# A change to a kernel

A Trainium2 kernel in Tile for eight cores. Each change is traced through the code before it is run; then its result is given, and at the end why.

## The inputs

From the reference program:

~~~python
D_MODEL = 2048
BATCH = 1
SEQ = 256
DEPTH = 1
MEM_LEN = 256
HEAD_DIM = 128
CONV_WIDTH = D_MODEL // 2
ATTN_WIDTH = D_MODEL - CONV_WIDTH
N_ATTN_HEADS = ATTN_WIDTH // HEAD_DIM
CONV_KERNEL = 31
MOBA_BLOCK = 256
MOBA_TOPK = 3
MOBA_Q_CHUNK = 16
N_XATTN_HEADS = 4
XATTN_HEAD_DIM = 128
XATTN_WIDTH = N_XATTN_HEADS * XATTN_HEAD_DIM
D_FF = 5632
ROPE_THETA = 10000.0
RMS_EPS = 1e-6
LN_EPS = 1e-5
FFN_RES_SCALE = 0.5
IN_PROJ_WIDTH = 2 * CONV_WIDTH + 3 * ATTN_WIDTH
NEG_INF = -1e30
kernel_name = 'hybrid_conformer_moba_macaron_layer'
_drawn_inputs = setup_float32
def setup_float32(seed: int = 0) -> dict:
    key = jax.random.key(0)
    ks = jax.random.split(key, 26)
    L = DEPTH
    def w(k, shape, fan_in):
        return jax.random.normal(k, shape, jnp.float32) * (fan_in ** -0.5)
    def gain(k, n):
        return 1.0 + 0.05 * jax.random.normal(k, (L, n), jnp.float32)
    def small(k, shape):
        return 0.02 * jax.random.normal(k, shape, jnp.float32)
    return {
        'x': jax.random.normal(ks[0], (BATCH, SEQ, D_MODEL), jnp.float32),
        'mem': jax.random.normal(ks[1], (BATCH, MEM_LEN, D_MODEL), jnp.float32),
        'ffn1_pre_g': gain(ks[2], D_MODEL),
        'ffn1_w_gu': w(ks[3], (L, D_MODEL, 2 * D_FF), D_MODEL),
        'ffn1_w_down': w(ks[4], (L, D_FF, D_MODEL), D_FF),
        'ffn1_post_g': gain(ks[5], D_MODEL),
        'mix_pre_g': gain(ks[6], D_MODEL),
        'w_in': w(ks[7], (L, D_MODEL, IN_PROJ_WIDTH), D_MODEL),
        'conv_w_dw': w(ks[8], (L, CONV_KERNEL, CONV_WIDTH), CONV_KERNEL),
        'conv_b_dw': small(ks[9], (L, CONV_WIDTH)),
        'conv_ln_g': gain(ks[10], CONV_WIDTH),
        'conv_ln_b': small(ks[11], (L, CONV_WIDTH)),
        'w_out': w(ks[12], (L, CONV_WIDTH + ATTN_WIDTH, D_MODEL), CONV_WIDTH + ATTN_WIDTH),
        'mix_post_g': gain(ks[13], D_MODEL),
        'xattn_pre_g': gain(ks[14], D_MODEL),
        'mem_g': gain(ks[15], D_MODEL),
        'xattn_w_q': w(ks[16], (L, D_MODEL, XATTN_WIDTH), D_MODEL),
        'xattn_w_kv': w(ks[17], (L, D_MODEL, 2 * XATTN_WIDTH), D_MODEL),
        'xattn_w_o': w(ks[18], (L, XATTN_WIDTH, D_MODEL), XATTN_WIDTH),
        'xattn_post_g': gain(ks[19], D_MODEL),
        'ffn2_pre_g': gain(ks[20], D_MODEL),
        'ffn2_w_gu': w(ks[21], (L, D_MODEL, 2 * D_FF), D_MODEL),
        'ffn2_w_down': w(ks[22], (L, D_FF, D_MODEL), D_FF),
        'ffn2_post_g': gain(ks[23], D_MODEL),
    }
def setup_float32(seed=0):
    import zlib
    import numpy as np
    out = dict(_drawn_inputs(seed))
    spreads = {}
    factors = {'conv_ln_b': 4.165, 'ffn2_pre_g': 2.994, 'ffn2_post_g': 4.301}
    for name, (base, spread) in spreads.items():
        noise = np.random.default_rng([zlib.crc32(name.encode()), seed]).standard_normal(out[name].shape)
        drawn = base * np.exp(spread * noise) if base else spread * noise
        out[name] = __import__('jax').numpy.asarray(drawn.astype(out[name].dtype))
    for name, factor in factors.items():
        out[name] = (out[name] * factor).astype(out[name].dtype)
    return out
def setup_inputs():
    return {k: jnp.asarray(v).astype(jnp.bfloat16) for k, v in setup_float32(0).items()}
~~~

## The kernel

This version passes the check below.

~~~python
import numpy as np
import concourse.bass as bass
from concourse import mybir
from concourse.masks import make_identity
ALL = ("core_a", "core_b", "hbm")
P = 128
NCH = 16
FF = 704
BF = mybir.dt.bfloat16
F32 = mybir.dt.float32
AF = mybir.ActivationFunctionType
OP = mybir.AluOpType
AX = mybir.AxisListType
GROUPS = [list(range(8))]
WINDOW = 3
def input_shard_spec():
    return {
        "ffn1_w_down": (None, ALL, None),
        "ffn2_w_down": (None, ALL, None),
        "conv_w_dw": (None, None, ALL),
        "conv_b_dw": (None, ALL),
        "conv_ln_g": (None, ALL),
        "conv_ln_b": (None, ALL),
        "xattn_w_kv": (None, None, ALL),
    }
def _rope_tables():
    inv = 1.0 / (10000.0 ** (np.arange(0, 128, 2, dtype=np.float32) / np.float32(128)))
    ang = np.arange(256, dtype=np.float32)[:, None] * inv[None, :].astype(np.float32)
    c, s = np.cos(ang).T.astype(np.float32), np.sin(ang).T.astype(np.float32)
    t = np.zeros((128, 2, 256), np.float32)
    t[:64, 0], t[64:, 0] = c, c
    t[:64, 1], t[64:, 1] = s, -s
    return t
def kernel(tc, ins, outs):
    nc = tc.nc
    out = outs[0]
    PE, ACT, DVE, POOL, SP = nc.tensor, nc.scalar, nc.vector, nc.gpsimd, nc.sync
    pid = SP.partition_id()
    rope_dram = nc.inline_tensor(_rope_tables(), "rope_tables")
    SYNC = mybir.DependencyInfo(mybir.DependencyClass.Sync, mybir.DependencyReason.DATA)
    import contextlib
    with contextlib.ExitStack() as es:
        pool = es.enter_context(tc.sbuf_pool(name="per", bufs=1))
        tmp = es.enter_context(tc.sbuf_pool(name="tmp", bufs=1))
        pp = es.enter_context(tc.psum_pool(name="pp", bufs=1))
        def T(shape, dt, name, **k):
            return pool.tile(shape, dt, name=name, **k)
        def PS(shape, dt=F32, tag="big"):
            return pp.tile(shape, dt, name="ps_" + tag, tag=tag, bufs={"big": 6, "sm": 2}[tag])
        ACT.preload_act_table_set("natural_log_exp_and_others")
        loads, hold = [], []
        plan = []
        def S(t, fn):
            plan.append((t, len(plan), fn))
        def run_plan():
            for t_, i_, fn in sorted(plan, key=lambda e: e[:2]):
                print("\nSTEP", i_, t_, fn.__qualname__.split(".")[-1] if "<lambda>" not in fn.__qualname__ else fn.__code__.co_names, nc.get_next_instruction_name(), flush=True)
                fn()
            plan.clear()
        def L(dst, src, window=WINDOW):
            d = SP.dma_start(out=dst, in_=src)
            if hold:
                tc.add_manual_dep(d.ins, hold.pop().name, SYNC, reason="pace")
            if len(loads) >= window:
                tc.add_manual_dep(d.ins, loads[-window].ins.name, SYNC, reason="pace")
            loads.append(d)
        g1a = T([16, P], BF, "g1a")
        ACT.dma_start(out=g1a[:], in_=ins["ffn1_pre_g"][0].rearrange("(c p) -> c p", p=P))
        xT = T([P, NCH, 256], BF, "xT", tag="xT")
        DVE.memset(xT[:, 0, 0:1], 0.0)
        xin2 = T([P, 2, 2048], BF, "xin2", tag="xin")
        xin = [xin2[:, h, :] for h in range(2)]
        for q in range(2):
            for h in range(2):
                L(xin[h][:, q * 1024:(q + 1) * 1024], ins["x"][0, h * P:(h + 1) * P, q * 1024:(q + 1) * 1024])
        def gu_tiles(n):
            w = ins[f"ffn{n}_w_gu"][0].rearrange("k (two n) -> k two n", two=2)
            ts = []
            for c in range(NCH):
                t = T([P, 2, FF], BF, f"wgu_{n}_{c}", tag=f"wgu{c}")
                L(t[:], w[c * P:(c + 1) * P, :, bass.ds(pid * FF, FF)], WINDOW)
                ts.append(t)
            return ts
        def dn_tiles(n):
            w = ins[f"ffn{n}_w_down"][0]
            ts = [None] * 6
            for k in (4, 5, 0, 1, 2, 3):
                t = wd5 if k == 5 else T([P, 2048], BF, f"wd_{n}_{k}", tag=f"wd{k}" if n == 1 else "wkv" if k == 4 else f"win{k}")
                if k < 5:
                    for q in range(2):
                        L(t[:, q * 1024:(q + 1) * 1024], w[k * P:(k + 1) * P, q * 1024:(q + 1) * 1024], WINDOW)
                elif n == 1:
                    POOL.memset(t[0:64, :], 0.0)
                    L(t[64:128, :], w[640:704, :])
                ts[k] = t
            return ts
        wd5 = T([P, 2048], BF, "wd5")
        hT = T([P, 6, 256], BF, "hT")
        DVE.memset(hT[0:64, 5, :], 0.0)
        xo = T([32, 2048], BF, "xo", tag="U0")
        mo = T([32, 2048], BF, "mo", tag="U1")
        pid_a = ACT.partition_id()
        for h in range(2):
            ACT.dma_start(out=xo[h * 16:(h + 1) * 16, :], in_=ins["x"][0, bass.ds(pid_a * 16 + h * P, 16), :])
        ACT.dma_start(out=mo[:], in_=ins["mem"][0, bass.ds(pid_a * 32, 32), :])
        wgu1 = gu_tiles(1)
        wd1 = dn_tiles(1)
        win_d = ins["w_in"][0].rearrange("k (s n) -> k s n", s=5)
        winc = [T([P, 4, 2, P], BF, f"winc{g}", tag=f"winc{g}") for g in range(4)]
        wina = [T([P, 4, 3, P], BF, f"win{g}", tag=f"win{g}") for g in range(4)]
        def Lwin(ts, s0, s1):
            for g in range(4):
                for s in range(s0, s1):
                    L(ts[g][:, :, s - s0, :], win_d[g * 512:(g + 1) * 512, s, bass.ds(pid * P, P)].rearrange("(c p) n -> p c n", p=P), 4)
        Lwin(winc, 0, 2)
        Lwin(wina, 2, 5)
        rope = T([P, 2, 256], F32, "rope")
        S(20.0, lambda: ACT.dma_start(out=rope[:], in_=rope_dram[:, :, :]))
        wo = T([P, 2, 2048], BF, "wo")
        for s in (1, 0):
            L(wo[:, s, :], ins["w_out"][0, bass.ds(pid * P + s * 1024, P), :])
        wkv = T([P, NCH, P], BF, "wkv", tag="wkv")
        wq4, wxo = [], []
        def behind(ins):
            hold.append(ins)
        def load_kv():
            behind(mark["1", 1])
            wkv_d = ins["xattn_w_kv"][0].rearrange("(c p) n -> p c n", p=P)
            for q in range(4):
                L(wkv[:, q * 4:(q + 1) * 4, :], wkv_d[:, q * 4:(q + 1) * 4, :], 4)
        def load_q():
            behind(mark["ln", 0])
            wq4.extend(T([P, 4, 512], BF, f"wq{g}", tag=f"wd{g}") for g in range(4))
            wq_d = ins["xattn_w_q"][0].rearrange("(c p) n -> p c n", p=P)
            for g in range(4):
                for s in range(2):
                    L(wq4[g][:, 2 * s:2 * s + 2], wq_d[:, g * 4 + 2 * s:g * 4 + 2 * s + 2, :], 4)
        def load_xo():
            behind(mark["2", 0])
            wxoA = T([P, 2, 2048], BF, "wxoA", tag="xT")
            wxoB = [T([P, 2048], BF, f"wxo{q}", tag=("wqa", "wd4")[q - 2]) for q in (2, 3)]
            wxo.extend([wxoA[:, 0, :], wxoA[:, 1, :], wxoB[0], wxoB[1]])
            wxo_d = ins["xattn_w_o"][0].rearrange("(c p) n -> p c n", p=P)
            for q in range(4):
                for s in range(2):
                    L(wxo[q][:, s * 1024:(s + 1) * 1024], wxo_d[:, q, s * 1024:(s + 1) * 1024], 4)
        mark = {}
        wgu2, wd2 = [], []
        ident = T([P, P], BF, "ident")
        make_identity(nc, ident[:])
        g1 = T([P, P], BF, "g1")
        g2 = T([64, P], BF, "g2")
        vecs = ["ffn1_pre_g", "ffn1_post_g", "mix_pre_g", "mix_post_g", "xattn_pre_g", "xattn_post_g", "ffn2_pre_g", "ffn2_post_g"]
        for i, v in enumerate(vecs):
            POOL.dma_start(out=g1[i * 16:(i + 1) * 16, :], in_=ins[v][0].rearrange("(c p) -> c p", p=P))
        DVE.memset(g2[:], 0.0)
        POOL.dma_start(out=g2[0:16, :], in_=ins["mem_g"][0].rearrange("(c p) -> c p", p=P))
        POOL.dma_start(out=g2[16:47, :], in_=ins["conv_w_dw"][0])
        POOL.dma_start(out=g2[47:48, :], in_=ins["conv_b_dw"][:, :])
        POOL.dma_start(out=g2[48:49, :], in_=ins["conv_ln_g"][:, :])
        POOL.dma_start(out=g2[49:50, :], in_=ins["conv_ln_b"][:, :])
        ones_d = T([P, P], BF, "ones_d")
        DVE.memset(ones_d[:], 1.0 / 2048)
        ones_f = T([P, P], F32, "ones_f")
        DVE.memset(ones_f[:], 1.0)
        ones_8 = T([8, P], F32, "ones_8")
        DVE.memset(ones_8[:], 1.0 / 1024)
        eps_r = T([P, 1], F32, "eps_r")
        DVE.memset(eps_r[:], 1e-6)
        mask = T([P, P], BF, "mask")
        DVE.memset(mask[:], 0.0)
        POOL.affine_select(out=mask[:], in_=mask[:], pattern=[[-1, P]], compare_op=OP.is_ge, fill=-1e30, base=0, channel_multiplier=1)
        gX = T([P, NCH], F32, "gX")
        pst = PS([P, 16], BF, "sm")
        PE.transpose(pst[:], g1a[:], ident[0:16, 0:16])
        DVE.tensor_copy(gX[:], pst[:])
        def bc_tok(g, n=16):
            return g.unsqueeze(2).broadcast_to([P, NCH, n])
        def bc_chunk(r):
            return r.unsqueeze(1).broadcast_to([P, NCH, 16])
        def rows_T(rows, g, dst, q, tag="sm"):
            pt = PS([P, 4, 256], BF, tag)
            for j in range(4):
                c = q * 4 + j
                for h in range(2):
                    PE.transpose(pt[:, j, h * P:(h + 1) * P], rows[h][:, c * P:(c + 1) * P], ident[:])
            for j in range(4):
                c = q * 4 + j
                if j % 2:
                    ACT.activation(dst[:, c, :], pt[:, j, :], AF.Copy, scale=g[:, c:c + 1])
                else:
                    DVE.tensor_scalar(dst[:, c, :], pt[:, j, :], g[:, c:c + 1], None, op0=OP.mult)
        def rows_rms(rows, rB, h, t):
            def squares():
                ss = tmp.tile([P, 2], F32, name="ss", bufs=2)
                for q in range(2):
                    s = slice(q * 1024, (q + 1) * 1024)
                    junk = tmp.tile([P, 1024], BF, name="junk", tag="gl_s", bufs=2)
                    if q == 0:
                        ACT.activation(junk[:], rows[h][:, s], AF.Square, accum_out=ss[:, 0:1])
                    else:
                        DVE.scalar_tensor_tensor(junk[:], rows[h][:, s], 1.0, rows[h][:, s], op0=OP.mult, op1=OP.mult, accum_out=ss[:, 1:2])
                st = tmp.tile([P, 1], F32, name="sst", bufs=2)
                DVE.tensor_tensor(st[:], ss[:, 0:1], ss[:, 1:2], op=OP.add)
                rs = tmp.tile([P, 1], F32, name="rs1", bufs=2)
                ACT.activation(rs[:], st[:], AF.Ln, bias=eps_r[:], scale=1.0 / 2048)
                ACT.activation(rs[:], rs[:], AF.Exp, scale=-0.5)
                dg = tmp.tile([P, P], F32, name="dgr", bufs=2)
                DVE.tensor_scalar(dg[:], ident[:], rs[:], None, op0=OP.mult)
                S_[h] = dg
            def spread():
                pr = PS([P, P], F32, "sm")
                PE.matmul(pr[:], lhsT=ones_f[:], rhs=S_[h][:], start=True, stop=True)
                DVE.tensor_copy(rB[:, h * P:(h + 1) * P], pr[:])
            S_ = [None, None]
            S(t, squares)
            S(t + 6, spread)
        def sigmoid(e, g):
            ACT.activation(e, g, AF.Exp, scale=-1.0)
            ACT.activation(e, e, AF.Ln, bias=1.0)
            ACT.activation(e, e, AF.Exp, scale=-1.0)
        class GateUp:
            def __init__(self, w, rhs, rB, h):
                self.w, self.rhs, self.rB, self.h = w, rhs, rB, h
                self.banks = [PS([P, 2, 2, P]) for _ in range(3)]
                self.started = set()
                self.fin = {}
            def mm(self, j, c):
                r = self.banks[j // 2][:, j % 2]
                w = self.w
                if j < 5:
                    for u in range(2):
                        st = j // 2 not in self.started
                        self.started.add(j // 2)
                        PE.matmul(r[:, u, :], lhsT=w[c][:, u, j * P:(j + 1) * P], rhs=self.rhs(c), start=st, stop=(c == NCH - 1), skip_group_check=True)
                else:
                    assert 2 in self.started
                    for u in range(2):
                        PE.matmul(r[u * 64:(u + 1) * 64, 0, :], lhsT=w[c][:, u, 640:704], rhs=self.rhs(c), start=False, stop=(c == NCH - 1), skip_group_check=True, tile_position=(0, u * 64))
            def k_major(self, c):
                for j in (4, 0, 1, 2, 3):
                    self.mm(j, c)
            def m_major(self, c0, ts, t_end, dt=0.003):
                for i, (t, b) in enumerate(zip(ts, (2, 0, 1))):
                    for j in (2 * b, 2 * b + 1):
                        def step(j=j):
                            for c in range(0 if j == 5 else c0, NCH):
                                self.mm(j, c)
                        S(t + (j % 2) * dt / 3, step)
                    S(t + dt, lambda b=b: self.evac(b))
                    S(ts[i + 1] + dt + 0.001 if i < 2 else t_end, lambda b=b: self.fin[b]())
            def evac(self, b):
                r = self.banks[b]
                gs = tmp.tile([P, 2, 2, P], F32, name="gl_s", tag="gl_s", bufs=2)
                gc = tmp.tile([P, 2, P], F32, name="gl_g", bufs=2)
                e = tmp.tile([P, 2, P], F32, name="gl_e", bufs=2)
                cols = slice(self.h * P, (self.h + 1) * P)
                hTb = hT[:, 2 * b:2 * b + 2, cols]
                rB = self.rB
                if b < 2:
                    DVE.tensor_tensor(gs[:].rearrange("p a b t -> p (a b) t"), r[:].rearrange("p a b t -> p (a b) t"), rB.unsqueeze(1).broadcast_to([P, 4, P]), op=OP.mult)
                    DVE.tensor_scalar(gc[:], gs[:, :, 0, :], -40.0, None, op0=OP.max)
                    sigmoid(e[:], gc[:])
                    DVE.tensor_tensor(gs[:, :, 1, :], gc[:], gs[:, :, 1, :], op=OP.mult)
                    self.fin[b] = lambda: DVE.tensor_tensor(hTb, gs[:, :, 1, :], e[:], op=OP.mult)
                else:
                    DVE.tensor_tensor(gs[:, 0], r[:, 0], rB.unsqueeze(1).broadcast_to([P, 2, P]), op=OP.mult)
                    DVE.tensor_tensor(gs[:, 1, 0, :], r[:, 1, 0, :], rB, op=OP.mult)
                    DVE.tensor_scalar(gc[:, 0, :], gs[:, 0, 0, :], -40.0, None, op0=OP.max)
                    DVE.tensor_scalar(gc[64:128, 1, :], gs[0:64, 1, 0, :], -40.0, None, op0=OP.max)
                    sigmoid(e[:, 0, :], gc[:, 0, :])
                    sigmoid(e[64:128, 1, :], gc[64:128, 1, :])
                    DVE.tensor_tensor(gs[:, 0, 1, :], gc[:, 0, :], gs[:, 0, 1, :], op=OP.mult)
                    DVE.tensor_tensor(gs[64:128, 1, 1, :], gc[64:128, 1, :], gs[64:128, 1, 0, :], op=OP.mult)
                    def fin():
                        DVE.tensor_tensor(hTb[:, 0, :], gs[:, 0, 1, :], e[:, 0, :], op=OP.mult)
                        DVE.tensor_tensor(hTb[64:128, 1, :], gs[64:128, 1, 1, :], e[64:128, 1, :], op=OP.mult)
                    self.fin[b] = fin
        Y = [None, None]
        def new_Y(h, nm):
            Y[h] = T([P, 8, NCH, 16], BF, f"Y{h}_{nm}", tag=f"Y{h}")
            return Y[h]
        def evac_Y(y, m0, ps, on=None):
            o = y[:, :, m0:m0 + 4, :].rearrange("p s m t -> p m s t")
            i = ps[:].rearrange("p (m s t) -> p m s t", m=4, s=8)
            if on == "dve" or on is None and m0 % 8 == 0:
                DVE.tensor_copy(o, i)
            else:
                ACT.copy(o, i)
        def down(w, hT, h, y, t, nm, tag="big", on=None, t_last=None, order=(4, 5, 0, 1, 2, 3)):
            def group(q, ks):
                for j in range(4):
                    m = q * 4 + j
                    for k in ks:
                        PE.matmul(pd[q][:, j * P:(j + 1) * P], lhsT=w[k][:, m * P:(m + 1) * P], rhs=hT[:, k, h * P:(h + 1) * P],
                                  start=(j == 0 and k == order[0]), stop=(k == order[-1]), skip_group_check=True)
            pd = [None] * 4
            def early(q):
                if q == 0:
                    new_Y(h, nm)
                pd[q] = PS([P, 512], F32, tag)
                group(q, order[:4])
            def whole(q):
                pd[q] = PS([P, 512], F32, tag)
                group(q, order)
            def ev(q):
                evac_Y(y(), q * 4, pd[q], "dve" if t_last and q == 3 else on)
            S(t, lambda: early(0))
            S(t + 1.0, lambda: early(1))
            S(t + 2.1, lambda: group(0, order[4:]))
            S(t + 2.101, lambda: ev(0))
            S(t + 2.6, lambda: group(1, order[4:]))
            S(t + 2.601, lambda: ev(1))
            S(t + 3.2, lambda: whole(2))
            S(t + 3.201, lambda: ev(2))
            S(t_last or t + 4.8, lambda: whole(3))
            S((t_last or t + 4.8) + 0.001, lambda: ev(3))
        def reduce_scatter(h, y, nm):
            R = T([P, NCH, 16], BF, f"R{h}_{nm}", tag=f"R{h}")
            with tc.collective(replica_groups=GROUPS, shared_outs=[R[:].rearrange("p c t -> p (c t)")], shared_ins=[y[:].rearrange("p s c t -> p s (c t)")], sems=1, stream=f"s{h}") as cc:
                src, dst = y[:].rearrange("p s c t -> p s (c t)"), R[:].rearrange("p c t -> p (c t)")
                inc = cc.remote_dma_broadcast_einops(dst, src, remote_sem=cc.sems[0], reduce="R p S n -> S p n", op=OP.add)
                cc.wait_inc(cc.sems[0], inc, acquire=[dst], acquire_for_writing=[src])
            return R
        def all_gather(h, u, nm, rv=None):
            U = T([P, 8, NCH, 16], BF, f"U{h}_{nm}", tag=f"U{h}")
            dst, src = U[:].rearrange("p r c t -> p r (c t)"), u[:].rearrange("p c t -> p (c t)")
            if rv is None:
                with tc.collective(replica_groups=GROUPS, shared_outs=[dst], sems=1, stream=f"s{h}") as cc:
                    inc = cc.remote_dma_broadcast_einops(dst, src, remote_sem=cc.sems[0], repeat="R p n -> S p R n")
                    cc.wait_inc(cc.sems[0], inc, acquire=[dst])
                return U
            rB = T([P, 8, 16], F32, f"rB{h}_{nm}", tag=f"rB{h}")
            with tc.collective(replica_groups=GROUPS, shared_outs=[dst, rB[:]], sems=2, stream=f"s{h}") as cc:
                inc = cc.remote_dma_broadcast_einops(dst, src, remote_sem=cc.sems[0], repeat="R p n -> S p R n")
                inc2 = cc.remote_dma_broadcast_einops(rB[:], rv[:], remote_sem=cc.sems[1], repeat="R p n -> S p R n")
                cc.wait_inc(cc.sems[0], inc, acquire=[dst])
                cc.wait_inc(cc.sems[1], inc2, acquire=[rB[:]])
            return U, rB[:].rearrange("p r t -> p (r t)")
        class Stats:
            def __init__(self, h):
                self.h = h
            def squares(self, v):
                self.sq = tmp.tile([P, NCH, 16], BF, name=f"st_sq{self.h}")
                return ACT.activation(self.sq[:], v, AF.Square).ins
            def sums(self):
                self.ps = PS([P, 16], F32, "sm")
                for c in range(NCH):
                    PE.matmul(self.ps[:], lhsT=ones_d[:], rhs=self.sq[:, c, :], start=(c == 0), stop=(c == NCH - 1))
            def rsqrt(self):
                self.sums()
                r = tmp.tile([P, 16], F32, name=f"st_r{self.h}", bufs=2)
                ACT.activation(r[:], self.ps[:], AF.Ln, bias=eps_r[:])
                ACT.activation(r[:], r[:], AF.Exp, scale=-0.5)
                self.r = r
        def post_norm(y, gname, hprev, nm, h, t, done, pre=None):
            st = Stats(h)
            def first():
                mark[nm, h] = st.squares(y())
                st.t1 = tmp.tile([P, NCH, 16], F32, name=f"pn_t1{h}", tag=f"wa{h}")
                DVE.tensor_tensor(st.t1[:], y(), bc_tok(GV[gname]), op=OP.mult)
            def last():
                hn = T([P, NCH, 16], F32, f"hres{h}_{nm}", tag=f"hres{h}_{'ab'[ord(nm) % 2]}")
                t2 = tmp.tile([P, NCH, 16], F32, name=f"pn_t2{h}", tag=f"wb{h}")
                DVE.tensor_tensor(t2[:], st.t1[:], bc_chunk(st.r[:]), op=OP.mult)
                DVE.tensor_tensor(hn[:], t2[:], hprev(), op=OP.add)
                u = None
                if pre is not None:
                    u = tmp.tile([P, NCH, 16], BF, name=f"pr_u{h}")
                    DVE.tensor_tensor(u[:], hn[:], bc_tok(GV[pre]), op=OP.mult)
                done(hn, u)
            S(t, first)
            S(t + 0.5, st.rsqrt)
            S(t + 1.2, last)
        def pre_scale(v, h, t, done):
            st = Stats(h)
            S(t, lambda: st.squares(v()))
            def scale():
                st.rsqrt()
                done(st.r)
            S(t + 0.5, scale)
        rBx = T([P, 256], F32, "rBx", tag="rB_rows")
        for q in range(4):
            S(1 + q, lambda q=q: rows_T(xin, gX, xT, q, "big" if q < 2 else "sm"))
        for h in range(2):
            rows_rms(xin, rBx, h, 9.0 + h)
        gA = GateUp(wgu1, lambda c: xT[:, c, 0:P], rBx[:, 0:P], 0)
        gB = GateUp(wgu1, lambda c: xT[:, c, P:256], rBx[:, P:256], 1)
        tk = 7.3
        def K(g, c):
            nonlocal tk
            S(tk, lambda: g.k_major(c))
            tk += 0.66
        nb = 0
        for c in range(12):
            K(gA, c)
            if c % 3 != 2:
                K(gB, nb)
                nb += 1
        for c in range(nb, 11):
            K(gB, c)
        gA.m_major(12, (23.6, 25.5, 26.6), 27.704)
        gB.m_major(11, (27.7, 29.7, 37.5), 38.3)
        gT = T([P, 8, NCH], F32, "gT")
        g2T = T([P, 64], F32, "g2T")
        GV = {v: gT[:, i, :] for i, v in enumerate(vecs)}
        GV["mem_g"] = g2T[:, 0:16]
        conv_b, ln_g, ln_b = g2T[:, 47:48], g2T[:, 48:49], g2T[:, 49:50]
        diag = T([P, 31, P], BF, "diag")
        def gains():
            pst = PS([P, P], BF, "sm")
            PE.transpose(pst[:], g1[:], ident[:])
            DVE.tensor_copy(gT[:].rearrange("p a b -> p (a b)"), pst[:])
            for i in (1, 7):
                DVE.tensor_scalar(gT[:, i, :], gT[:, i, :], 0.5, None, op0=OP.mult)
            pst = PS([P, 64], BF, "sm")
            PE.transpose(pst[:], g2[:], ident[0:64, 0:64])
            DVE.tensor_copy(g2T[:], pst[:])
        S(17, gains)
        def diags():
            for k in range(31):
                DVE.tensor_scalar(diag[:, k, :], ident[:], g2T[:, 16 + k:17 + k], None, op0=OP.mult)
        S(18.5, diags)
        h0 = [T([P, NCH, 16], F32, f"h0_{h}", tag=f"hres{h}_a") for h in range(2)]
        def own_rows():
            pt = PS([P, NCH, 32], BF, "sm")
            for c in range(NCH):
                PE.transpose(pt[:, c, :], xo[:, c * P:(c + 1) * P], ident[0:32, 0:32])
            for h in range(2):
                DVE.tensor_copy(h0[h][:], pt[:, :, h * 16:(h + 1) * 16])
        S(38.7, own_rows)
        h1, h2, h3 = [None, None], [None, None], [None, None]
        U1, U2 = [None, None], [None, None]
        Rs = [None, None]
        uu, rr_ = [None, None], [None, None]
        def ffn_down(w, hT, h, t, tag, nm, t_last=None):
            down(w, hT, h, lambda: Y[h], t, nm, tag, "act" if tag == "sm" else None, t_last)
            def rs():
                Rs[h] = reduce_scatter(h, Y[h], nm)
            S(t_last + 0.5 if t_last else t + 6.6, rs)
        def into_mixer(h, t):
            def done(hn, u):
                h1[h], uu[h] = hn, u
            post_norm(lambda: Rs[h][:], "ffn1_post_g", lambda: h0[h][:], "1", h, t, done, "mix_pre_g")
            def ag(r):
                U1[h] = all_gather(h, uu[h], "m", r)
            pre_scale(lambda: h1[h][:], h, t + 2.0, ag)
        ffn_down(wd1, hT, 0, 31.0, "sm", "f1")
        ffn_down(wd1, hT, 1, 38.8, "big", "f1", 46.5)
        S(47.0, lambda: L(wd5[64:128, :], ins["ffn2_w_down"][0, 640:704, :]))
        into_mixer(0, 45.0)
        into_mixer(1, 59.4)
        ybuf = T([P, 30 + 256], BF, "ybuf")
        DVE.memset(ybuf[:, 0:30], 0.0)
        kT = T([P, 256], BF, "kT")
        qT = T([P, 256], BF, "qT")
        Vn = T([P, 2, P], BF, "Vn")
        scale = float(P) ** -0.5
        mixT = [T([P, 2, P], BF, f"mixT{h}") for h in range(2)]
        MIX = ("wc0", "wc8", "glu", "wq0", "cv0", "cv1", "wq8", "co", "cs", "sh", "wq12", "rope", "sc", "sm", "n1", "sm2", "pT", "n2", "val", "wo1", "n3", "wo2", "rs")
        def mixer(h, t):
            t = dict(zip(MIX, t))
            t0 = h * P
            c_ = {}
            def ht(shape, dt, name, tag=None):
                c_[name] = tmp.tile(shape, dt, name=f"{name}{h}", tag=f"{tag or name}{h}")
                return c_[name]
            def win_conv(c0):
                if c0 == 0:
                    c_["psG"] = PS([P, 2, P])
                for c in range(c0, c0 + 8):
                    for s in (1, 0):
                        PE.matmul(c_["psG"][:, s, :], lhsT=winc[c // 4][:, c % 4, s, :], rhs=U1[h][0][:, :, c, :], start=(c == 0 and s == 1), stop=(c == NCH - 1), skip_group_check=True)
            def win_qkv(c0, n=8):
                if c0 == 0:
                    c_["psA"] = PS([P, 3, P])
                for c in range(c0, c0 + n):
                    for s in (0, 1, 2):
                        PE.matmul(c_["psA"][:, s, :], lhsT=wina[c // 4][:, c % 4, s, :], rhs=U1[h][0][:, :, c, :], start=(c == 0 and s == 0), stop=(c == NCH - 1), skip_group_check=True)
            def conv_glu():
                rB = U1[h][1]
                gs = ht([P, 2, P], F32, "cv_s", "wa")
                DVE.tensor_tensor(gs[:], c_["psG"][:], rB.unsqueeze(1).broadcast_to([P, 2, P]), op=OP.mult)
                gc = ht([P, P], F32, "cv_g")
                DVE.tensor_scalar(gc[:], gs[:, 1, :], -40.0, None, op0=OP.max)
                sigmoid(gc[:], gc[:])
                rr = ht([P, 2, P], F32, "rr", "wb")
                DVE.tensor_tensor(rr[:], rope[:, :, t0:t0 + P], rB.unsqueeze(1).broadcast_to([P, 2, P]), op=OP.mult)
            def conv_in():
                DVE.tensor_tensor(ybuf[:, 30 + t0:30 + t0 + P], c_["cv_g"][:], c_["cv_s"][:, 0, :], op=OP.mult)
            def conv(k0, k1):
                if k0 == 0:
                    c_["pc"] = PS([P, P])
                for k in range(k0, k1):
                    PE.matmul(c_["pc"][:], lhsT=diag[:, k, :], rhs=ybuf[:, t0 + k:t0 + k + P], start=(k == 0), stop=(k == 30))
            def roping():
                psA, rr = c_["psA"], c_["rr"]
                m1 = ht([P, 2, P], F32, "rp1", "wc")
                DVE.tensor_tensor(m1[:], psA[:, 0:2, :], rr[:, 0:1, :].broadcast_to([P, 2, P]), op=OP.mult)
                m2 = ht([P, 2, P], F32, "rp2")
                for a, b in ((0, 64), (64, 0)):
                    DVE.tensor_tensor(m2[a:a + 64], psA[b:b + 64, 0:2, :], rr[b:b + 64, 1:2, :].broadcast_to([64, 2, P]), op=OP.mult)
                DVE.tensor_tensor(qT[:, t0:t0 + P], m1[:, 0, :], m2[:, 0, :], op=OP.add)
                DVE.tensor_tensor(kT[:, t0:t0 + P], m1[:, 1, :], m2[:, 1, :], op=OP.add)
                DVE.tensor_tensor(ht([P, P], BF, "vT")[:], psA[:, 2, :], U1[h][1], op=OP.mult)
            def conv_out():
                yc = ht([P, 2, P], F32, "yc")
                ACT.activation(yc[:, 1, :], c_["pc"][:], AF.Square, bias=conv_b)
                ACT.activation(yc[:, 0, :], c_["pc"][:], AF.Identity, bias=conv_b)
            nk = (h + 1) * P
            def scores():
                c_["pS"] = PS([P, nk])
                PE.matmul(c_["pS"][:], lhsT=qT[:, t0:t0 + P], rhs=kT[:, 0:nk], start=True, stop=False, skip_group_check=True)
                PE.matmul(c_["pS"][:, t0:t0 + P], lhsT=ident[:], rhs=mask[:], start=False, stop=True, skip_group_check=True)
            def turn_v():
                c_["pv"] = PS([P, P], BF, "sm")
                PE.transpose(c_["pv"][:], c_["vT"][:], ident[:])
                ACT.copy(Vn[:, h, :], c_["pv"][:])
            def conv_stats():
                c_["pstat"] = PS([1, 256], F32)
                PE.matmul(c_["pstat"][:], lhsT=ones_f[:, 0:1], rhs=c_["yc"][:].rearrange("p a b -> p (a b)"), start=True, stop=True)
            def share_stats():
                stl = T([1, 256], F32, f"stl{h}")
                ACT.copy(stl[:], c_["pstat"][:])
                c_["ST"] = ST = T([8, 256], F32, f"ST{h}")
                with tc.collective(replica_groups=GROUPS, shared_outs=[ST[:]], sems=1, stream=f"s{h}") as cc:
                    inc = cc.remote_dma_broadcast_einops(ST[:], stl[:], remote_sem=cc.sems[0], repeat="R p n -> S (R p) n")
                    cc.wait_inc(cc.sems[0], inc, acquire=[ST[:]])
            def softmax():
                pS = c_["pS"]
                mx = ht([P, 1], F32, "mx")
                DVE.reduce_max(mx[:], pS[:], axis=AX.X)
                nb = ht([P, 1], F32, "nb")
                DVE.tensor_scalar(nb[:], mx[:], -scale, None, op0=OP.mult)
                ACT.activation(ht([P, nk], F32, "prb", "wb")[:], pS[:], AF.Exp, bias=nb[:], scale=scale, accum_out=ht([P, 1], F32, "sm_")[:])
            def softmax2():
                rc = ht([P, 1], F32, "rc")
                DVE.reciprocal(rc[:], c_["sm_"][:])
                DVE.tensor_scalar(ht([P, nk], BF, "pnb")[:], c_["prb"][:], rc[:], None, op0=OP.mult)
            def probs_T():
                c_["pT"] = pT = PS([P, 2, P], BF, "sm")
                for b in range(h + 1):
                    PE.transpose(pT[:, b, :], c_["pnb"][:, b * P:(b + 1) * P], ident[:])
                DVE.tensor_copy(ht([P, 2, P], BF, "pTs")[:, 0:h + 1, :], pT[:, 0:h + 1, :])
            def values():
                pO = PS([P, P])
                for b in range(h + 1):
                    PE.matmul(pO[:], lhsT=Vn[:, b, :], rhs=c_["pTs"][:, b, :], start=(b == 0), stop=(b == h))
                ACT.copy(mixT[h][:, 1, :], pO[:])
            def norm():
                pM = PS([P, 2, P], F32, "sm")
                PE.matmul(pM[:].rearrange("p a b -> p (a b)"), lhsT=ones_8[:], rhs=c_["ST"][:], start=True, stop=True)
                mu2 = ht([P, P], F32, "mu2")
                mark["ln", h] = ACT.activation(mu2[:], pM[:, 0, :], AF.Square).ins
                xc = ht([P, P], F32, "lnxc", "wc")
                DVE.tensor_tensor(xc[:], c_["yc"][:, 0, :], pM[:, 0, :], op=OP.subtract)
                var = ht([P, P], F32, "lnvar")
                DVE.scalar_tensor_tensor(var[:], mu2[:], -1.0, pM[:, 1, :], op0=OP.mult, op1=OP.add)
                DVE.tensor_scalar(var[:], var[:], 0.0, 1e-5, op0=OP.max, op1=OP.add)
                ACT.activation(var[:], var[:], AF.Ln)
                ACT.activation(var[:], var[:], AF.Exp, scale=-0.5)
                DVE.tensor_scalar(xc[:], xc[:], ln_g, None, op0=OP.mult)
            def norm2():
                xc, var = c_["lnxc"], c_["lnvar"]
                DVE.tensor_tensor(xc[:], xc[:], var[:], op=OP.mult)
                DVE.tensor_scalar(xc[:], xc[:], ln_b, -40.0, op0=OP.add, op1=OP.max)
                sigmoid(var[:], xc[:])
            def norm3():
                DVE.tensor_tensor(mixT[h][:, 0, :], c_["lnxc"][:], c_["lnvar"][:], op=OP.mult)
            pw = [None] * 4
            def wout(q, ss):
                if 1 in ss:
                    if q == 0:
                        new_Y(h, "m")
                    pw[q] = PS([P, 512])
                for s in ss:
                    for j in range(4):
                        m = q * 4 + j
                        PE.matmul(pw[q][:, j * P:(j + 1) * P], lhsT=wo[:, s, m * P:(m + 1) * P], rhs=mixT[h][:, s, :], start=(j == 0 and s == 1), stop=(s == 0), skip_group_check=True)
            def rs():
                Rs[h] = reduce_scatter(h, Y[h], "m")
            S(t["wc0"], lambda: win_conv(0))
            S(t["wc8"], lambda: win_conv(8))
            S(t["wq0"], lambda: win_qkv(0))
            S(t["glu"], conv_glu)
            S(t["glu"] + 0.001, conv_in)
            S(t["cv0"], lambda: conv(0, 16))
            S(t["cv1"], lambda: conv(16, 31))
            S(t["wq8"], lambda: win_qkv(8, 4))
            S(t["co"], conv_out)
            S(t["cs"], conv_stats)
            S(t["sh"], share_stats)
            S(t["wq12"], lambda: win_qkv(12, 4))
            S(t["rope"], roping)
            S(t["sc"], scores)
            S(t["sc"] + 0.001, turn_v)
            S(t["sm"], softmax)
            S(t["n1"], norm)
            S(t["sm2"], softmax2)
            S(t["pT"], probs_T)
            S(t["n2"], norm2)
            S(t["val"], values)
            for q in range(2):
                S(t["wo1"] + q * 0.2, lambda q=q: wout(q, (1,)))
            S(t["n3"], norm3)
            for q in range(2):
                S(t["wo2"] + q * 0.2, lambda q=q: wout(q, (0,)))
                S(t["wo2"] + q * 0.2 + 0.01, lambda q=q: evac_Y(Y[h], q * 4, pw[q]))
            for q in range(2, 4):
                S(t["wo2"] + 0.1 + q * 0.2, lambda q=q: wout(q, (1, 0)))
                S(t["wo2"] + 0.1 + q * 0.2 + 0.01, lambda q=q: evac_Y(Y[h], q * 4, pw[q]))
            S(t["rs"], rs)
        MT = T([P, 8, NCH, 32], BF, "MT", tag="xin")
        KV = T([P, 8, 256], BF, "KV")
        Vx = T([P, 2, 4, P], BF, "Vx")
        mT = T([P, NCH, 32], BF, "mT")
        def memory(t, tkv, tvt):
            c_ = {}
            def squares():
                c_["ss"] = ss = tmp.tile([32, 1], F32, name="mss")
                junk = tmp.tile([P, 1024], BF, name="junk", tag="gl_s", bufs=2)
                c_["sb"] = sb = tmp.tile([32, 1], F32, name="msb")
                ACT.activation(junk[0:32, :], mo[:, 0:1024], AF.Square, accum_out=ss[:])
                junk = tmp.tile([P, 1024], BF, name="junk", tag="gl_s", bufs=2)
                DVE.scalar_tensor_tensor(junk[0:32, :], mo[:, 1024:2048], 1.0, mo[:, 1024:2048], op0=OP.mult, op1=OP.mult, accum_out=sb[:])
                DVE.tensor_tensor(ss[:], ss[:], sb[:], op=OP.add)
                ACT.activation(ss[:], ss[:], AF.Ln, bias=eps_r[0:32, :], scale=1.0 / 2048)
                ACT.activation(ss[:], ss[:], AF.Exp, scale=-0.5)
                DVE.tensor_scalar(mo[:, 0:1024], mo[:, 0:1024], ss[:], None, op0=OP.mult)
                ACT.activation(mo[:, 1024:2048], mo[:, 1024:2048], AF.Copy, scale=ss[:])
            def turn():
                pt = PS([P, NCH, 32], BF, "sm")
                for c in range(NCH):
                    PE.transpose(pt[:, c, :], mo[:, c * P:(c + 1) * P], ident[0:32, 0:32])
                DVE.tensor_tensor(mT[:], pt[:], GV["mem_g"].unsqueeze(2).broadcast_to([P, NCH, 32]), op=OP.mult)
                dst, src = MT[:].rearrange("p r c t -> p r (c t)"), mT[:].rearrange("p c t -> p (c t)")
                with tc.collective(replica_groups=GROUPS, shared_outs=[dst], sems=1, stream="k") as cc:
                    inc = cc.remote_dma_broadcast_einops(dst, src, remote_sem=cc.sems[0], repeat="R p n -> S p R n")
                    cc.wait_inc(cc.sems[0], inc, acquire=[dst])
            def kv(c0, n):
                if c0 == 0:
                    c_["psk"] = PS([P, 256], F32)
                psk = c_["psk"]
                for c in range(c0, c0 + n):
                    PE.matmul(psk[:], lhsT=wkv[:, c, :], rhs=MT[:, :, c, :], start=(c == 0), stop=(c == NCH - 1))
            def kv_out():
                psk = c_["psk"]
                kvo = T([P, 256], BF, "kvo")
                DVE.tensor_copy(kvo[:], psk[:])
                with tc.collective(replica_groups=GROUPS, shared_outs=[KV[:]], sems=1, stream="k") as cc:
                    inc = cc.remote_dma_broadcast_einops(KV[:], kvo[:], remote_sem=cc.sems[0], repeat="R p n -> S p R n")
                    cc.wait_inc(cc.sems[0], inc, acquire=[KV[:]])
            def vt():
                for mb in range(2):
                    pv = PS([P, 4, P], BF, "sm")
                    for a in range(4):
                        PE.transpose(pv[:, a, :], KV[:, 4 + a, mb * P:(mb + 1) * P], ident[:])
                    DVE.tensor_copy(Vx[:, mb], pv[:])
            S(t, squares)
            S(t + 31.6, turn)
            for t, c0, n in tkv:
                S(t, lambda c0=c0, n=n: kv(c0, n))
            S(t + 0.001, kv_out)
            S(tvt, vt)
        def xattn(h, t):
            c_ = {}
            def ht(shape, dt, name, tag=None):
                c_[name] = tmp.tile(shape, dt, name=f"{name}{h}", tag=f"{tag or name}{h}")
                return c_[name]
            def done(hn, u):
                h2[h], uu[h] = hn, u
            def setr(r):
                rr_[h] = r
            post_norm(lambda: Rs[h][:], "mix_post_g", lambda: h1[h][:], "2", h, t, done, "xattn_pre_g")
            pre_scale(lambda: h2[h][:], h, t + 1.9, setr)
            def queries(as_):
                if 0 in as_:
                    c_["pq"] = PS([P, 4, 16])
                    DVE.memset(ht([P, 4, 32], BF, "xq")[:], 0.0)
                for a in as_:
                    for c in range(NCH):
                        PE.matmul(c_["pq"][:, a, :], lhsT=wq4[c // 4][:, c % 4, a * P:(a + 1) * P], rhs=uu[h][:, c, :], start=(a == 0 and c == 0), stop=(c == NCH - 1), skip_group_check=True)
            def scores():
                q = c_["xq"]
                DVE.tensor_tensor(q[:, :, 0:16], c_["pq"][:], rr_[h][:].unsqueeze(1).broadcast_to([P, 4, 16]), op=OP.mult)
                c_["pS"] = pS = PS([P, 256])
                for a in range(4):
                    PE.matmul(pS[a * 32:(a + 1) * 32, :], lhsT=q[:, a, :], rhs=KV[:, a, :], start=True, stop=True, tile_position=(0, a * 32), skip_group_check=True)
            def softmax():
                pS = c_["pS"]
                mx = ht([P, 1], F32, "xmx")
                DVE.reduce_max(mx[:], pS[:], axis=AX.X)
                nb = ht([P, 1], F32, "xnb")
                DVE.tensor_scalar(nb[:], mx[:], -scale, None, op0=OP.mult)
                pr = ht([P, 256], F32, "xpr", "wa")
                sm = ht([P, 1], F32, "xsm")
                ACT.activation(pr[:], pS[:], AF.Exp, bias=nb[:], scale=scale, accum_out=sm[:])
            def softmax2():
                rc = ht([P, 1], F32, "xrc")
                DVE.reciprocal(rc[:], c_["xsm"][:])
                DVE.tensor_scalar(ht([P, 256], BF, "xpn")[:], c_["xpr"][:], rc[:], None, op0=OP.mult)
            def probs_T():
                pT = PS([P, 2, P], BF, "sm")
                for b in range(2):
                    PE.transpose(pT[:, b, :], c_["xpn"][:, b * P:(b + 1) * P], ident[:])
                DVE.tensor_copy(ht([P, 2, P], BF, "xpTs")[:], pT[:])
            def values():
                pO = PS([P, 4, 16], F32, "sm")
                first = True
                for a in range(4):
                    for b in range(2):
                        PE.matmul(pO[:, a, :], lhsT=Vx[:, b, a, :], rhs=c_["xpTs"][:, b, a * 32:a * 32 + 16], start=first, stop=(b == 1), skip_group_check=True)
                        first = False
                DVE.tensor_copy(ht([P, 4, 16], BF, "xo_")[:], pO[:])
            def project():
                c_["py"] = py = PS([P, NCH, 16], F32)
                first = True
                for m in range(NCH):
                    for a in range(4):
                        PE.matmul(py[:, m, :], lhsT=wxo[a][:, m * P:(m + 1) * P], rhs=c_["xo_"][:, a, :], start=first, stop=(a == 3), skip_group_check=True)
                        first = False
            def done3(hn, u):
                h3[h], uu[h] = hn, u
            def ag(r):
                U2[h] = all_gather(h, uu[h], "f2", r)
            S(t + 2.0, lambda: queries((0, 1)))
            S(t + 2.7, lambda: queries((2, 3)))
            S(t + 4.2, scores)
            S(t + 5.0, softmax)
            S(t + 5.001, softmax2)
            S(t + 6.4, probs_T)
            S(t + 7.0, values)
            S(t + 7.5, project)
            post_norm(lambda: c_["py"][:], "xattn_post_g", lambda: h2[h][:], "3", h, t + 9.3, done3, "ffn2_pre_g")
            pre_scale(lambda: h3[h][:], h, t + 11.3, ag)
        mixer(0, (51.2, 52.2, 53.4, 53.3, 55.5, 56.5, 57.6, 57.7, 58.4, 58.5, 58.9, 59.7, 61.6, 61.7, 62.0, 62.9, 63.2, 63.1, 64.0, 64.5, 65.2, 65.6, 68.0))
        mixer(1, (68.7, 69.7, 70.9, 70.8, 74.2, 77.6, 72.4, 79.0, 79.6, 79.7, 73.6, 75.6, 79.8, 80.9, 82.4, 83.5, 84.0, 84.2, 84.5, 85.0, 85.5, 86.0, 88.5))
        memory(18.0, ((61.65, 0, 4), (62.1, 4, 8), (64.8, 12, 4)), 71.0)
        xattn(0, 72.8)
        def load_ffn2():
            wgu2.extend(gu_tiles(2))
            wd2.extend(dn_tiles(2))
        S(59.41, load_kv)
        S(62.01, load_q)
        S(72.81, load_xo)
        S(72.82, load_ffn2)
        xattn(1, 93.5)
        def ffn2_up(h, t):
            c_ = {}
            def start():
                U, rB = U2[h]
                g = c_["g"] = GateUp(wgu2, lambda c: U[:, :, c, :], rB, h)
                tail.mm, tail.evac, g.fin = g.mm, g.evac, tail.fin
            tail = GateUp.__new__(GateUp)
            tail.fin = {}
            def km(c):
                if c == 0:
                    start()
                c_["g"].k_major(c)
            for c in range(8):
                S(t + c * 0.66, lambda c=c: km(c))
            tail.m_major(8, (t + 5.3, t + 7.8, t + 10.0), t + 12.5)
        of2 = T([P, 2, 2048], BF, "of2", tag="xin")
        def finish(h, t):
            c_ = {}
            def done(hn, u):
                c_["ub"] = ub = tmp.tile([P, NCH, 16], BF, name=f"pr_u{h}")
                DVE.tensor_copy(ub[:], hn[:])
            post_norm(lambda: Rs[h][:], "ffn2_post_g", lambda: h3[h][:], "4", h, t, done)
            def ag():
                c_["U"] = all_gather(h, c_["ub"], "fin")
            def back():
                c_["Uc"] = Uc = T([P, NCH, 8, 16], BF, f"Uc{h}", tag=f"Y{h}")
                DVE.tensor_copy(Uc[:], c_["U"][:].rearrange("p r c t -> p c r t"))
            def turn(q):
                c_[q] = pt = PS([P, 4, P], BF, "sm")
                for j in range(4):
                    PE.transpose(pt[:, j, :], c_["Uc"][:, q * 4 + j].rearrange("p r t -> p (r t)"), ident[:])
            def put(q):
                of, pt = of2[:, h, :], c_[q]
                if q % 2:
                    ACT.copy(of[:, q * 512:(q + 1) * 512], pt[:].rearrange("p a b -> p (a b)"))
                else:
                    DVE.tensor_copy(of[:, q * 512:(q + 1) * 512], pt[:].rearrange("p a b -> p (a b)"))
                c_["n"] = c_.get("n", 0) + 1
                if c_["n"] == 4:
                    SP.dma_start(out=out[0, h * P:(h + 1) * P, :], in_=of)
            S(t + 2.2, ag)
            S(t + 5.0, back)
            for q in range(4):
                S(t + 5.01 + q * 0.01, lambda q=q: turn(q))
                S(t + 5.011 + q * 0.01, lambda q=q: put(q))
        ffn2_up(0, 86.7)
        ffn_down(wd2, hT, 0, 100.0, "big", "f2")
        ffn2_up(1, 106.5)
        ffn_down(wd2, hT, 1, 120.0, "big", "f2")
        finish(0, 112.0)
        finish(1, 132.0)
        with tc.manual_schedule(engines={mybir.EngineType.PE, mybir.EngineType.Activation, mybir.EngineType.DVE}):
            run_plan()
~~~

## The check

Each version is built for the chip and then run in the instruction-level simulator with its race detector on. The run must end, and the outputs must be finite and agree with the reference within bounds. A version can fail by a data race, a semaphore race, a deadlock, NaN or inf, wrong values, a read of memory that it has not written, or a refusal by the build. The simulator fills memory that was never written with NaN and refuses most reads of bytes that still belong to an earlier tile. Tile gives a tile its slot at its first write; tiles of one tag take their slots in the order in which the code first writes them, while other ready work may be reordered; a deadlock over slots is found when the kernel is built.

## Change 1, to the kernel above

~~~diff
--- before.py
+++ after.py
@@ -13,6 +13,21 @@
 AX = mybir.AxisListType
 GROUPS = [list(range(8))]
 WINDOW = 3
+ORDER = (
+    1, 2, 3, 4, 9, 10, 11, 5, 12, 13, 7, 14, 15, 16, 17, 18, 19, 20, 6, 21, 22, 8, 23, 56,
+    24, 25, 158, 57, 26, 27, 28, 0, 29, 30, 31, 32, 33, 34, 36, 37, 38, 35, 40, 41, 42, 39, 44, 45,
+    46, 43, 48, 49, 50, 47, 59, 60, 61, 62, 63, 64, 65, 66, 67, 68, 52, 53, 54, 51, 69, 55, 58, 70,
+    71, 72, 82, 83, 74, 84, 76, 73, 77, 85, 86, 159, 78, 92, 93, 79, 75, 94, 81, 99, 103, 95, 96, 80,
+    87, 97, 98, 183, 100, 104, 88, 89, 101, 105, 102, 106, 90, 107, 160, 109, 91, 108, 110, 161, 112, 111, 162, 115,
+    113, 114, 116, 118, 120, 122, 119, 117, 121, 125, 123, 184, 163, 126, 127, 124, 128, 129, 132, 164, 136, 130, 165, 166,
+    137, 131, 185, 133, 138, 134, 167, 168, 169, 170, 171, 140, 172, 173, 174, 142, 135, 175, 176, 139, 177, 178, 141, 179,
+    143, 145, 146, 147, 186, 144, 180, 181, 182, 148, 149, 151, 153, 152, 155, 205, 206, 156, 207, 208, 209, 210, 150, 154,
+    157, 187, 188, 211, 212, 213, 214, 189, 190, 217, 218, 221, 215, 222, 219, 191, 192, 223, 193, 194, 220, 216, 225, 195,
+    196, 197, 224, 198, 199, 200, 201, 226, 227, 202, 203, 204, 228, 229, 230, 231, 232, 233, 236, 237, 238, 239, 240, 241,
+    234, 242, 243, 235, 267, 244, 245, 248, 249, 252, 246, 250, 247, 253, 254, 251, 255, 268, 269, 256, 257, 258, 259, 260,
+    261, 262, 263, 264, 265, 270, 271, 272, 274, 275, 273, 276, 277, 278, 279, 266, 280, 281, 282, 283, 284, 285, 286, 287,
+    288, 289, 291, 292, 290,
+)
 def input_shard_spec():
     return {
         "ffn1_w_down": (None, ALL, None),
@@ -53,7 +68,7 @@
         def S(t, fn):
             plan.append((t, len(plan), fn))
         def run_plan():
-            for t_, i_, fn in sorted(plan, key=lambda e: e[:2]):
+            for t_, i_, fn in (plan[k] for k in ORDER):
                 print("\nSTEP", i_, t_, fn.__qualname__.split(".")[-1] if "<lambda>" not in fn.__qualname__ else fn.__code__.co_names, nc.get_next_instruction_name(), flush=True)
                 fn()
             plan.clear()
~~~

### Trace

1. The diff, hunk by hunk.
 - Hunk 1 adds the tuple `ORDER`, 293 step numbers. It touches no buffer itself.
 - Hunk 2 replaces `sorted(plan, key=lambda e: e[:2])` with `(plan[k] for k in ORDER)`. The order in which step bodies are traced changes, and with it the instruction order on PE, ACT and DVE, which are listed in `tc.manual_schedule(engines={...})`. Affected: PSUM tags "big" (6) and "sm" (2), tmp tags such as `gl_s`, `gl_e`, `wa0`, `wb0`, and collectives. No shapes change.

2. Numbering of `plan`, counted from the `S` calls.
 - 0 rope, 1-4 `rows_T`, 5-8 `rows_rms`, 9-31 `K`, 32-43 `gA.m_major`, 44-55 `gB.m_major`.
 - 56 gains, 57 diags, 58 own_rows, 59-69 down h0, 70-80 down h1, 81 the wd5 load, 82-86 and 87-91 `into_mixer`.
 - 92-124 and 125-157 `mixer`, 33 steps each. 158-164 memory. 165-182 `xattn(0)`, 18 steps. 183-186 loads. 187-204 `xattn(1)`.
 - 205-224 `ffn2_up(0)`, 225-235 down, 236-255 `ffn2_up(1)`, 256-266 down, 267-279 and 280-292 finish.
 - The last number is 292, the largest in `ORDER`. No range error.

3. First part, 1 to 72. Sorting by time gives 1-4, 9 (7.3), 10, 11, 5 (9.0), 12, 13, 7 and so on to 59-68, 52, 53, 54, 51, 69, 55, 58, 70, 71, 72. `ORDER` prints the same list, so this stretch is unchanged, and it also supports the numbering.

4. 72 to 98: `72, 82, 83, 74, 84, 76, 73, 77, 85, 86, 159, 78, 92, 93, 79, 75, 94, 81, 99, 103, 95, 96, 80, 87, 97, 98`. Does any step read a name too early?
 - 82 reads `Rs[0]`, set by 69. 92 reads `U1[0]`, set by 86. 80 scatters `Y[1]` after 73, 75, 77, 79.
 - 81 overwrites `wd5` after its last matmul reader, 78.
 - "big" slots in order: pd0, pd1, pd2, pd3, psG, psA make six; the seventh, `pc` in 97, takes a slot whose readers 73, 75, 77 and 79 are already placed. Closed.

5. 183 calls `behind(mark["1", 1])`, set in 87, which precedes it. 184 needs `mark["ln", 0]` from 108; 185 needs `mark["2", 0]` from 165. All precede. The loads keep the order 81, 183, 184, 185, 186, so the `loads[-window]` chain is unchanged.

6. Mixer h0: 101 follows 100; 107, 109, 110, 112 are in order; 108, 111, 115 likewise. Then `113, 114, 116, 118, 120, 122, 119, 117, 121, 125, 123`. Live "big" tiles at 125: psk, pw0 to pw3 and psG of h1, six. 127 is the seventh, and 117, 119, 121, 123 and 163 all come before it. Rs 124 follows all four evacuations. No shortage.

7. Mixer h1 beside xattn 0. `139` (Vn) precedes `145`; `140, 142, 143` hold; `135` follows `134`; `141` follows `135`. Shared tmp tags: `prb1` on `wb1` comes after `rr` is last read in 137; `xpr` on `wa0` after `pn_t1` is read in 167.
 - At 205 three gate banks are wanted while pw0, pw2 and pw3 are live (150, 154 and 156 come later). pw1 was drained by 152. Three plus three is six, so it fits exactly. The later evacuations wait on nothing after 205 on PE.

8. Now `ffn2_up(0)`. Its `tail.m_major` adds, per bank, two steps, an evac, a fin: bank 2 is 213, 214, 215 (evac), 216 (fin); bank 0 is 217, 218, 219, 220; bank 1 is 221, 222, 223, 224.
 - `ORDER` prints `213, 214, 189, 190, 217, 218, 221, 215, 222, 219, 191, 192, 223, 193, 194, 220, 216, 225, 195, 196, 197, 224`.
 - Evac order: 215, 219, 223. Fin order: 220, 216, 224. Both 220 and 216 stand after 223.

9. Slots used by evac: `gs = tmp.tile([P, 2, 2, P], F32, name="gl_s", tag="gl_s", bufs=2)`, and `e` with `bufs=2`.
 - 215 writes gs#1. Its last reader is the fin of bank 2, `DVE.tensor_tensor(hTb[:, 0, :], gs[:, 0, 1, :], e[:, 0, :], op=OP.mult)` and the line after it, step 216.
 - 219 writes gs#2. Its last reader is `self.fin[b] = lambda: DVE.tensor_tensor(hTb, gs[:, :, 1, :], e[:], op=OP.mult)`, step 220.
 - 223 first-writes gs#3 with `DVE.tensor_tensor(gs[:]...)`. Both slots are held. Earlier `gl_s` users (`junk` in 5, 7, 158 and the evacs of `gA` and `gB`) are long finished and give no third slot.
 - Could gs#1 or gs#2 be freed earlier? Their readers are the fins, on DVE, issued after 223 on the same DVE stream. 223 waits for 216 or 220; each of them waits behind 223 in DVE order. That is a cycle with one engine.

10. Does the old order avoid it? With t = 86.7: evac 2 at t+5.303, evac 0 at t+7.803, fin 2 at ts[1]+0.004 = t+7.804, evac 1 at t+10.003, fin 0 at t+10.004. Fin 2 came before evac 1, so a slot was free. The change moved both fins behind evac 1.

11. Same question for h1: `246, 250, 247, 253, 254, 251, 255`. Fin 2 (247) precedes evac 1 (254), so two slots suffice. Only the h0 half is broken.

12. The finish steps: `272, 274, 275, 273, 276` and `289, 291, 292, 290` swap puts. Two "sm" tiles at a time, and `c_["n"] == 4` sends the row after all four puts whichever is last. Closed.

13. Weighing. No step reads an unwritten name, and PSUM fits. The `gl_s` cycle at 223 does not depend on timing as long as `manual_schedule` holds DVE in traced order, which its name and engine set indicate, though its body is not printed. The build should find the slot deadlock before simulation starts. Forecast: deadlock at build.

Verdict before the run: it deadlocks (chance of passing: 4 in 100).

### Result

The version deadlocked.

~~~text
concourse.bass_interp.DeadlockException: Deadlock detected!
Tile gl_s_2617 (needed by I-2620, InstTensorTensor from kernel.py::276) is waiting for a slot of tag 'gl_s' (without tag= or offset=, a tile's tag is its name) of pool 'tmp' (bufs=2); all of that tag's slots are held by gl_s_2517, gl_s_2550.
If the tiles on a line above must be live at the same time, raise bufs= for their tag or give some of them another tag.
Core 0, ins I-2621, InstTensorScalarPtr from kernel.py::277 deadlocked waiting for instruction I-2620, InstTensorTensor from kernel.py::276 to complete in instruction I-2621
Core 0, ins I-2622, InstActivation from kernel.py::234 deadlocked waiting for instruction I-2621, InstTensorScalarPtr from kernel.py::277 to complete in instruction I-2622
Core 0, ins I-2623, InstActivation from kernel.py::235 deadlocked waiting for instruction I-2622, InstActivation from kernel.py::234 to complete in instruction I-2623
Core 0, ins I-2624, InstActivation from kernel.py::236 deadlocked waiting for instruction I-2623, InstActivation from kernel.py::235 to complete in instruction I-2624
Core 0, ins I-2625, InstTensorTensor from kernel.py::279 deadlocked waiting for instruction I-2621, InstTensorScalarPtr from kernel.py::277 to complete in instruction I-2625
Core 0, ins I-2625, InstTensorTensor from kernel.py::279 deadlocked waiting for instruction I-2620, InstTensorTensor from kernel.py::276 to complete in instruction I-2625
Core 0, ins I-2660, InstTensorTensor from kernel.py::700 deadlocked waiting for instruction I-2625, InstTensorTensor from kernel.py::279 to start in instruction I-2660
Core 0, ins I-2662, InstMatmult from kernel.py::703 deadlocked waiting for instruction I-2660, InstTensorTensor from kernel.py::700 to complete in instruction I-2662
Core 0, ins I-2663, InstMatmult from kernel.py::703 deadlocked waiting for instruction I-2660, InstTensorTensor from kernel.py::700 to complete in instruction I-2663
Core 0, ins I-2663, InstMatmult from kernels/til
~~~

## Trying a fix

Step 9 found it: `gl_s_2617`, needed by I-2620, is the tile of step 223; `gl_s_2517` and `gl_s_2550` belong to 215 and 219, whose fins 216 and 220 stand later in `ORDER`. A repair must put one fin before 223; 216 releases the older tile.

~~~diff
--- before.py
+++ after.py
@@ -23,5 +23,5 @@
     137, 131, 185, 133, 138, 134, 167, 168, 169, 170, 171, 140, 172, 173, 174, 142, 135, 175, 176, 139, 177, 178, 141, 179,
     143, 145, 146, 147, 186, 144, 180, 181, 182, 148, 149, 151, 153, 152, 155, 205, 206, 156, 207, 208, 209, 210, 150, 154,
-    157, 187, 188, 211, 212, 213, 214, 189, 190, 217, 218, 221, 215, 222, 219, 191, 192, 223, 193, 194, 220, 216, 225, 195,
+    157, 187, 188, 211, 212, 213, 214, 189, 190, 217, 218, 221, 215, 222, 219, 191, 192, 216, 223, 193, 194, 220, 225, 195,
     196, 197, 224, 198, 199, 200, 201, 226, 227, 202, 203, 204, 228, 229, 230, 231, 232, 233, 236, 237, 238, 239, 240, 241,
     234, 242, 243, 235, 267, 244, 245, 248, 249, 252, 246, 250, 247, 253, 254, 251, 255, 268, 269, 256, 257, 258, 259, 260,
~~~

Step 216 reads only what 215 made, so it can finish before 223 and return one `gl_s` and one `gl_e` slot. Steps 216 and 220 still precede 225, and 224 precedes 227. The tuple keeps its 293 entries and no buffer grows. The other three `m_major` tails already have this order. The remaining risk is a second slot or PSUM cycle hidden behind this one; a recount of the tags shows none. Chance of passing: 91 in 100.

The patched version passed the check.

The run confirms that placing 216 before 223 frees a slot and that no later part of `ORDER` fails the check; the patched version was not run on a chip. The patch cures the fault and gives up only 216's late place. "A repair must put one fin before 223" is too strong: three slots for both `gl_s` and `gl_e` would also break the wait, if the space allows, untested.

## Why change 1 failed

A tile keeps its slot until its last reader is done, so a third first write needs one of the two earlier `fin` steps ahead of it. The limit comes from `bufs=2` in `evac`, the fixed DVE order from `tc.manual_schedule`. Before the change, the sort by time put fin 216, at t + 7.804, ahead of evac 223, at t + 10.003, so two slots sufficed.

On a chip. The build stops while the instructions are being ordered, so no program exists and nothing reaches a chip.

The trace in hindsight. The forecast was right. Steps 8 and 9 decided it: three evacs before either fin, with two slots. Two steps are false in part. Step 6 says "Live "big" tiles at 125: psk, pw0 to pw3 and psG of h1, six"; `ORDER` puts 119, 117 and 121 before 125, so pw0, pw1 and pw2 are already drained, leaving psk, pw3 and psG, three. The conclusion of no shortage there still stands. Step 10 ends with "The change moved both fins behind evac 1"; by its own times fin 0 (220, t + 10.004) already stood behind evac 1 (223, t + 10.003), so only fin 2 (216) was moved behind it. Moving that one step back was enough for the patched version to pass. Step 13 rested on the unprinted body of `manual_schedule`; the wait of I-2660 on the start of I-2625 supports it. The failing build stopped before the simulation, but the patched version ran with the rest of `ORDER` as it was, and its pass agrees with the PSUM and tag conclusions of steps 4, 6, 7 and 12.

To carry over. When a change reorders steps under a fixed engine order, count at each first write of a rotating tag how many earlier tiles of that tag still have a reader that must come after this write. If that number reaches `bufs`, no slot can come free; the last reader of any one of those tiles, not only of the oldest, is enough if it comes first. Do it separately for each repeated section, since here h0 broke while the h1 order kept a fin in front of the third evac.
